# A change to a kernel

A Trainium2 kernel in raw Bass. Each change is traced through the code before it is run; then its result is given, and at the end why.

## The inputs

From the reference program:

~~~python
D_MODEL = 1024
BATCH = 1
SEQ = 1024
DEPTH = 2
DEC_BATCH = 1
DEC_SEQ = 64
PAST_LEN = 256
CHUNK = 64
Q_BLOCK = 128
N_EVEN = (DEPTH + 1) // 2
N_ODD = DEPTH // 2
HEAD_DIM = 64
H_A = 4
DK_A = HEAD_DIM
DV_A = 2 * HEAD_DIM
H_B = 8
DK_B = HEAD_DIM
H_C = D_MODEL // HEAD_DIM
C_PAST_CHUNKS = 8
C_BAND_PAST = C_PAST_CHUNKS * CHUNK
REL_CLIP = 256
D_FF = 4 * D_MODEL
NORM_EPS = 1e-6
A_QK = H_A * 2 * DK_A
A_V = H_A * DV_A
B_QK = H_B * DK_B
D_IN_EVEN = 2 * A_QK + A_V + 3 * B_QK + H_B
D_MIX = A_V + B_QK
NEG_INF = -1e30
kernel_name = 'hybrid_streaming_encoder_step'
_drawn_inputs = setup_inputs
def setup_inputs(seed: int = 0) -> dict:
    key = jax.random.key(seed)
    ks = jax.random.split(key, 32)
    def nrm(k, shape, scale=1.0):
        return scale * jax.random.normal(k, shape, jnp.float32)
    w_c = min(C_BAND_PAST, PAST_LEN)
    return {
        'x_prompt': nrm(ks[0], (BATCH, SEQ, D_MODEL)),
        'x_sample': nrm(ks[1], (DEC_BATCH, DEC_SEQ, D_MODEL)),
        'cache_a_k': nrm(ks[2], (N_EVEN, DEC_BATCH, PAST_LEN, H_A, 2 * DK_A)),
        'cache_a_v': nrm(ks[3], (N_EVEN, DEC_BATCH, PAST_LEN, H_A, DV_A)),
        'cache_b_k': nrm(ks[4], (N_EVEN, DEC_BATCH, PAST_LEN, H_B, DK_B)),
        'cache_b_v': nrm(ks[5], (N_EVEN, DEC_BATCH, PAST_LEN, H_B, DK_B)),
        'cache_b_logf': jax.nn.log_sigmoid(2.0 + nrm(ks[6], (N_EVEN, DEC_BATCH, PAST_LEN, H_B), 0.5)),
        'cache_c_k': nrm(ks[7], (N_ODD, DEC_BATCH, w_c, H_C, HEAD_DIM)),
        'cache_c_v': nrm(ks[8], (N_ODD, DEC_BATCH, w_c, H_C, HEAD_DIM)),
        'w_in_even': nrm(ks[9], (N_EVEN, D_MODEL, D_IN_EVEN), D_MODEL ** -0.5),
        'b_forget': 2.0 + nrm(ks[10], (N_EVEN, H_B), 0.1),
        'lam_q1': nrm(ks[11], (N_EVEN, DK_A), 0.1),
        'lam_k1': nrm(ks[12], (N_EVEN, DK_A), 0.1),
        'lam_q2': nrm(ks[13], (N_EVEN, DK_A), 0.1),
        'lam_k2': nrm(ks[14], (N_EVEN, DK_A), 0.1),
        'subln_g': 1.0 + nrm(ks[15], (N_EVEN, DV_A), 0.05),
        'w_out_even': nrm(ks[16], (N_EVEN, D_MIX, D_MODEL), D_MIX ** -0.5),
        'w_in_odd': nrm(ks[17], (N_ODD, D_MODEL, 3 * D_MODEL), D_MODEL ** -0.5),
        'rel_bias': nrm(ks[18], (N_ODD, H_C, 2 * REL_CLIP + 1), 0.5),
        'w_out_odd': nrm(ks[19], (N_ODD, D_MODEL, D_MODEL), D_MODEL ** -0.5),
        'g_pre_mix': 1.0 + nrm(ks[20], (DEPTH, D_MODEL), 0.05),
        'g_post_mix': 1.0 + nrm(ks[21], (DEPTH, D_MODEL), 0.05),
        'g_pre_ffn': 1.0 + nrm(ks[22], (DEPTH, D_MODEL), 0.05),
        'g_post_ffn': 1.0 + nrm(ks[23], (DEPTH, D_MODEL), 0.05),
        'w_ffn_up': nrm(ks[24], (DEPTH, D_MODEL, D_FF), D_MODEL ** -0.5),
        'w_ffn_down': nrm(ks[25], (DEPTH, D_FF, D_MODEL), D_FF ** -0.5),
    }
def setup_inputs(seed=0):
    import zlib
    import numpy as np
    out = dict(_drawn_inputs(seed))
    spreads = {}
    factors = {}
    for name, (base, spread) in spreads.items():
        noise = np.random.default_rng([zlib.crc32(name.encode()), seed]).standard_normal(out[name].shape)
        drawn = base * np.exp(spread * noise) if base else spread * noise
        out[name] = __import__('jax').numpy.asarray(drawn.astype(out[name].dtype))
    for name, factor in factors.items():
        out[name] = (out[name] * factor).astype(out[name].dtype)
    return out
~~~

## The kernel

This version passes the check below. Parts that the changes do not touch are left out, as marked.

~~~python
import concourse.bass as bass
from concourse import mybir
from contextlib import ExitStack, contextmanager
P = 128
D_MODEL, D_FF = 1024, 4096
KT_D = D_MODEL // P
N_PROMPT, N_SAMPLE, N_CACHE = 1024, 64, 256
TOK = N_PROMPT + N_SAMPLE
CHUNKS = [(0, 384), (384, 384), (768, 320)]
GROUPS = 8
FF_GROUPS = 8
KCOLS = N_PROMPT + N_CACHE + N_SAMPLE
QCOLS = TOK + 64
C_BAND = 640
SAMPLE = 8
ORDER = [7, 6, 5, 4, 3, 2, 1, SAMPLE, 0]
S_AT = [24, 18, 12, 8, 4, 0, 0, 0, 0]
NEG = -1e30
EPS = 1e-6
# ... lines 20 to 30 left out
    first = SAMPLE if b == SAMPLE else k0 // P
# ... lines 32 to 34 left out
        self.what, self.block, self.m, self.tiles, self.engine = what, block, m, tiles, engine
# ... lines 36 to 58 left out
        u.bank = n % 2
        u.prev = flat[n - 2] if n >= 2 else None
    return slots, flat, count
USES = {k: bank_uses(k) for k in "ABC"}
class Section:
    def __init__(self, kind, layer, reps, per, units=0, att="", g0=0, proj=False, f=0, last=False, nxt=0):
        self.kind, self.layer, self.reps, self.per = kind, layer, reps, per
        self.units = units
        self.att, self.g0, self.proj = att, g0, proj
        self.f, self.last, self.nxt = f, last, nxt
        self.base, self.unit, self.loaded = {}, 0, 0
    def at(self, i, name, k=0):
        v = self.base.get(name, 0) + k
        return v if self.reps == 1 else i * self.per.get(name, 0) + v
# ... lines 73 to 76 left out
STAGE = [0, 1, 2, 0]
def stage_loads(units):
    return {f"ld{s}": 16 * sum(STAGE[u] == s for u in units) for s in range(3)}
def add(*counts):
# ... lines 81 to 86 left out
def make_sections():
# ... lines 88 to 102 left out
    for layer in (0, 1):
# ... lines 104 to 113 left out
        for f, reps in ((0, 1), (1, FF_GROUPS - 2), (FF_GROUPS - 1, 1)):
            last = f == FF_GROUPS - 1
# ... lines 116 to 118 left out
    base, unit, loaded = add(dict(whi=4, wlo=4), quad, {name: 1 for name in FROM_ONE}), 0, 4
    for s in out:
# ... lines 121 to 123 left out
        base = add(base, {name: v * s.reps for name, v in s.per.items()})
# ... lines 125 to 127 left out
def section(kind, layer, last=False):
    return next(s for s in SECTIONS if s.kind == kind and s.layer == layer and (not last or s.last))
NORMS = {0: dict(pre=("pre_mix", 0)), 1: dict(post=("post_mix", 0), pre=("pre_ffn", 0)),
         2: dict(post=("post_ffn", 0), pre=("pre_mix", 1)), 3: dict(post=("post_mix", 1), pre=("pre_ffn", 1)),
         4: dict(post=("post_ffn", 1))}
JOBS = [(n, c, part) for n in range(5) for c in range(3) for part in ("post", "pre") if part in NORMS[n]]
GAINS = [(which, layer) for which in ("pre_mix", "post_mix", "pre_ffn", "post_ffn") for layer in (0, 1)]
# ... lines 135 to 142 stand in the diff
LAST_TICK = 4 * 2 + 6
# ... lines 144 to 149 stand in the diff
    f32, f32r, bf16 = mybir.dt.float32, mybir.dt.float32r, mybir.dt.bfloat16
    ALU, ACT, AX = mybir.AluOpType, mybir.ActivationFunctionType, mybir.AxisListType
    ctx = ExitStack()
    with ctx:
        spot = [-(-nc.sbuf_base // 32) * 32]
        def place(name, offset, shape, dt=f32, size=4):
            for n in shape[1:]:
                size *= n
            assert offset + size <= nc.sbuf_usable_end, (name, offset, size)
            return nc.alloc_sbuf_tensor_at(name, shape, dt, offset=offset), offset + -(-size // 32) * 32
        def own(name, shape, dt=f32, size=4):
            t, spot[0] = place(name, spot[0], shape, dt, size)
            return t
        XH, XL = own("XH", [P, 8 * TOK], f32r), own("XL", [P, 8 * TOK], f32r)
# ... lines 164 to 166 left out
        ident, ones = own("ident", [P, P]), own("ones", [P, P])
        identb, trib = own("identb", [P, P], bf16, 2), own("trib", [P, P], bf16, 2)
        G = own("G", [P, 8 * KT_D])
        subg, bF, nlam = own("subg", [P, 1]), own("bF", [8, 1]), own("nlam", [P, 1])
        halfpow = own("halfpow", [P, 3])
        ST, RS = own("ST", [P, 3]), own("RS", [P, 3])
# ... lines 173 to 175 left out
        r, xb = spot[0], 8 * TOK * 4
        XRES, _ = place("XRES", r, [P, 8 * TOK])
        U, _ = place("U", r, [P, 8 * TOK], f32r)
        ACC, z = place("ACC", r + xb, [P, 8 * TOK])
        QT, z1 = place("QT", z, [P, TOK])
        KT, z1 = place("KT", z1, [P, KCOLS])
# ... lines 182 to 190 stand in the diff
        Kh, a = place("Kh", a, [P, KCOLS], f32r)
        Kl, a = place("Kl", a, [P, KCOLS], f32r)
        V, a = place("V", a, [P, 11, P])
        BIAS, a = place("BIAS", a, [P, 2, KCOLS])
        f0 = a
        PR, a = place("PR", a, [P, 2, 2, N_PROMPT])
        PT, a = place("PT", a, [P, 2, 8, P])
        OT, a = place("OT", a, [P, TOK])
        ON, a = place("ON", a, [P, P])
        assert a <= z
        ZF, f1 = place("ZF", f0, [8, KCOLS])
        FA, f1 = place("FA", f1, [8, KCOLS])
        LF, f1 = place("LF", f1, [8, KCOLS])
        NC, f1 = place("NC", f1, [8, KCOLS])
        ZZ, f1 = place("ZZ", f1, [8, KCOLS])
# ... lines 206 to 210 left out
        x_scr = [nc.dram_tensor(f"x_scr{n}", (P, 8 * TOK), f32).ap() for n in range(3)]
        o_scr = nc.dram_tensor("o_scr", (GROUPS, P, TOK), f32).ap()
# ... lines 213 to 215 left out
        ps = ctx.enter_context(nc.psum_tensor("ps", [P, 8, 512], f32))
        def semaphore(name):
            return ctx.enter_context(nc.semaphore("s_" + name))
        names = ("D evA evD "
# ... lines 220 to 223 left out
                 "ms rs on2 "
                 "ost os0 os1 ohi olo "
                 "uhi um uu").split()
# ... lines 227 to 233 stand in the diff
            if not isinstance(value, int) or value > 0:
                eng.wait_ge(sem[name], value)
        @contextmanager
# ... lines 237 to 242 left out
        def ct(buf, c, k, n=1):
            o, w = CHUNKS[c]
            return buf[:, 8 * o + k * w:8 * o + (k + n) * w]
        def gain(which, k):
            j = KT_D * GAINS.index(which) + k
            return G[:, j:j + 1]
# ... lines 249 to 255 left out
        def transposed(use, bank):
            rows = [P if use.what == "V" and t != SAMPLE + 2 else N_SAMPLE if use.what == "V" else t[1] for t in use.tiles]
            first = use.tiles[0] if use.what == "V" else use.tiles[0][0] // P
            buf = V[:, :, :] if use.what == "V" else PT[:, use.m, :, :]
            full = sum(n == P for n in rows)
            out = []
            if full:
                out.append((buf[:, first:first + full, :].rearrange("p t q -> p (t q)"), bank[:, 0:full * P]))
            if full < len(rows):
                last = use.tiles[-1] if use.what == "V" else first + full
                out.append((buf[0:N_SAMPLE, last, :], bank[0:N_SAMPLE, full * P:(full + 1) * P]))
            return out
        @block.sync
        def _(sp):
            def load_unit(sec, i, k, u, prev):
                n = sec.pick(i, sec.loaded + k, sec.per["wlo"])
                wait(sp, "wlo", sec.pick(i, sec.loaded + k - prev + 1, sec.per["wlo"]))
                sp.dma_start(WS[STAGE[u]][:, :], w_in[n, :, :]).then_inc(sem[f"ld{STAGE[u]}"], 16)
# ... lines 274 to 284 stand in the diff
            sp.wait_ge(sem["rel"], 3)
            sp.dma_start(rel_t.ap(), RB1[:, :]).then_inc(sem["rels"], 16)
            sp.wait_ge(sem["rels"], 16)
            sp.dma_start(toep_scr, bass.AP(rel_t, P - 1, [[768, 16], [-1, P], [1, C_BAND]])).then_inc(sem["toep"], 16)
            for sec in SECTIONS:
                if sec.kind == "T0":
                    wait(sp, "uu", sec.at(None, "uu"))
# ... lines 292 to 363 left out
        def _(pool):
            def lo_unit(sec, i, k, u):
                pool.wait_ge(sem["whi"], sec.pick(i, sec.loaded + k + 1, sec.per["wlo"]))
                pool.tensor_tensor(WL[u][:, :], WS[STAGE[u]][:, :], WH[u][:, :].bitcast(f32), ALU.subtract)\
                    .then_inc(sem["wlo"], 1)
            def norm(n, c, what):
                o, w = CHUNKS[c]
                cols = slice(8 * o, 8 * (o + w))
                if what == "post_load" and n in (2, 4):
                    pool.wait_ge(sem["D"], section("FF", n // 2 - 1, True).at(None, "D", 12 + 8 * (c + 1)))
                    pool.wait_ge(sem[f"xst{c}"], 16 * (n - 1))
                    pool.dma_start(ct(XRES, c, 0, 8), x_scr[n - 2][:, cols]).then_inc(sem[f"xl{c}"], 16)
                elif what in ("post_pow", "pre_pow"):
                    j = JOBS.index((n, c, what[:-4]))
                    pool.wait_ge(sem["st"], j + 1)
                    full = w // P
                    ins = pool.tensor_tensor(RS[:, 0:full], ST[:, 0:full], halfpow[:, 0:full], ALU.pow)
                    if w % P:
                        h = w % P
                        ins = pool.tensor_tensor(RS[0:h, full:full + 1], ST[0:h, full:full + 1], halfpow[0:h, 0:1], ALU.pow)
                    ins.then_inc(sem["pw"], 1)
                elif what == "post_x":
                    j = nth_of(n, c, "post")
                    pool.wait_ge(sem["xs"], j + 1)
                    pool.wait_ge(sem[f"xl{c}"], 16 * (n + 1))
                    pool.tensor_tensor(ct(XRES, c, 5, 3), ct(XRES, c, 5, 3), ct(ACC, c, 5, 3), ALU.add).then_inc(sem["xuP"], 1)
                    pool.wait_ge(sem["xuP"], j + 1)
                    pool.wait_ge(sem["xuD"], j + 1)
                    dst = y_out if n == 4 else x_scr[n - 1]
                    pool.dma_start(dst[:, cols], ct(XRES, c, 0, 8)).then_inc(sem[f"xst{c}"], 16)
                elif what == "pre_lo":
                    j = nth_of(n, c, "pre")
                    pool.wait_ge(sem["hh"], j + 1)
                    pool.tensor_tensor(ct(XL, c, 4, 4), ct(ACC, c, 4, 4), ct(XH, c, 4, 4).bitcast(f32), ALU.subtract)\
                        .then_inc(sem["hlP"], 1)
                    if n in (1, 3):
                        pool.wait_ge(sem["hlP"], j + 1)
                        pool.wait_ge(sem["hlD"], j + 1)
                        pool.memset(ct(ACC, c, 0, 8), 0.0).then_inc(sem["az"], 1)
# ... lines 403 to 421 stand in the diff
                        if s >= 6:
                            lo_unit(sec, None, s - 6, s - 6)
                        if sec.layer == 1:
                            norm_at(2, NORM_ON + s)
                elif sec.kind == "ATT":
                    if sec.g0 % GROUPS == 0:
                        norms_over(pool, sec)
                        pool.memset(Qh[:, TOK:QCOLS].bitcast(f32), 0.0).then_inc(sem["pad"], 1)
                        pool.memset(Ql[:, TOK:QCOLS].bitcast(f32), 0.0).then_inc(sem["pad"], 1)
                    with runs(pool, sec) as i:
# ... lines 432 to 443 left out
                        if not sec.proj:
                            lo_unit(sec, i, 0, 3)
                            for o in range(8):
                                pool.wait_ge(sem["ohi"], sec.at(i, "ohi", o + 1))
                                src = (QT, VT)[o % 2] if o < 7 else OT
                                for c, (t0, w) in enumerate(CHUNKS):
                                    ins = pool.tensor_tensor(ct(XL, c, o), src[:, t0:t0 + w], ct(XH, c, o).bitcast(f32), ALU.subtract)
                                ins.then_inc(sem["olo"], 1)
                elif sec.kind == "OUT":
                    n = 1 + 2 * sec.layer
                    pool.wait_ge(sem["D"], sec.at(None, "D", 1))
                    for c, (t0, w) in enumerate(CHUNKS):
                        if n == 3:
                            pool.wait_ge(sem[f"xst{c}"], 32)
# ... lines 458 to 463 stand in the diff
                else:
                    with runs(pool, sec) as i:
                        for t in range(12):
                            if t >= 8:
                                lo_unit(sec, i, t - 8, t - 8)
# ... lines 469 to 474 stand in the diff
                                norm_at(2 + 2 * sec.layer, t - 3)
                    if sec.last and sec.layer == 1:
                        for tick in range(NORM_ON, LAST_TICK + 1):
                            norm_at(4, tick)
        @block.scalar
        def _(act):
            def hi_unit(sec, i, k, u, uses, release):
                st = STAGE[u]
                act.wait_ge(sem[f"ld{st}"], sec.at(i, f"ld{st}", 16 * uses))
                wait(act, "D", release)
# ... lines 485 to 513 stand in the diff
                if u == 0:
                    act.activation(QT[:, t0:t0 + w], bank[:, 0:w], ACT.Copy, scale=0.125).then_inc(sem["evA"], 1)
                elif u == 1 and c < 2:
                    act.copy(KT[:, t0:t0 + w], bank[:, 0:w]).then_inc(sem["evA"], 1)
                elif u == 1:
                    act.copy(KT[:, t0:N_PROMPT], bank[:, 0:N_PROMPT - t0])
                    act.copy(KT[:, N_PROMPT + N_CACHE:], bank[:, N_PROMPT - t0:w]).then_inc(sem["evA"], 1)
                else:
                    act.copy(VT[:, t0:t0 + w], bank[:, 0:w]).then_inc(sem["evA"], 1)
            first = Section("START", 0, 1, {})
            act.nop().then_inc(sem["xA"], 1)
            for u in range(3):
# ... lines 526 to 534 stand in the diff
            act.copy(RB1[:, 0:383], RB0[:, 512:513].to_broadcast([16, 383])).then_inc(sem["rel"], 1)
            act.wait_ge(sem["const"], 96)
            act.wait_ge(sem["rels"], 16)
            for sec in SECTIONS:
                if sec.kind == "T0":
# ... lines 540 to 545 stand in the diff
                            norm_at(2, NORM_ON + s)
                    if sec.layer == 0:
                        for c, (t0, w) in enumerate(CHUNKS):
                            act.wait_ge(sem["D"], 10 + c)
                            act.activation(ZF[:, t0:t0 + w], ps[0:8, (9 + c) % 2, 0:w], ACT.Identity, bias=bF[:, 0:1])\
                                .then_inc(sem["evA"], 1)
# ... lines 552 to 554 left out
                        act.activation(FA[:, 0:TOK], FA[:, 0:TOK], ACT.Exp, scale=-1.0).then_inc(sem["fexp"], 1)
                        act.wait_ge(sem["fexp"], 1)
                        act.activation(FA[:, 0:TOK], FA[:, 0:TOK], ACT.Ln, bias=1.0).then_inc(sem["flog"], 1)
                elif sec.kind == "ATT":
# ... lines 559 to 562 left out
                    with runs(act, sec) as i:
                        def empty(use):
# ... lines 565 to 574 left out
                            for dst, src in transposed(use, bank):
                                ins = act.copy(dst, src)
# ... lines 577 to 594 left out
                        def output_hi(o):
# ... lines 596 to 600 left out
                            src = (QT, VT)[o % 2] if o < 7 else OT
                            for c, (t0, w) in enumerate(CHUNKS):
                                ins = act.copy(ct(XH, c, o), src[:, t0:t0 + w])
                            ins.then_inc(sem["ohi"], 1)
                        wait(act, "S", sec.at(i, "S"))
                        act.wait_ge(sem["evA"], sec.at(i, "evA"))
# ... lines 607 to 611 left out
                        for s in range(11):
# ... lines 613 to 629 left out
                            if sec.proj and s < 9:
                                empty_dense(s)
                                if s >= 6:
                                    hi_unit(sec, i, s - 6, s - 6, 1, sec.at(i, "D", s + 1))
                            if not sec.proj and 1 <= s < 8:
                                output_hi(s - 1)
                        if not sec.proj:
                            output_hi(7)
                elif sec.kind == "OUT":
                    for t in range(24):
# ... lines 640 to 645 stand in the diff
                            hi_unit(sec, None, 4 * q + u, u, uses, sec.at(None, "D", t + 1))
                        norm_at(1 + 2 * sec.layer, t - 15)
                else:
                    with runs(act, sec) as i:
                        for t in range(12):
                            c, u = t // 4, t % 4
                            w = CHUNKS[c][1]
# ... lines 653 to 655 left out
                            act.activation(TU[:, t % 2, 0:w], ps[:, t % 6, 0:w], ACT.Relu).then_inc(sem["evA"], 1)
                            act.wait_ge(sem["evA"], sec.at(i, "evA", t + 1))
                            if sec.f == 0:
                                act.wait_ge(sem[f"xst{c}"], 16 * (1 + 2 * sec.layer))
                            act.activation(ct(U, c, u), TU[:, t % 2, 0:w], ACT.Square).then_inc(sem["uhi"], 1)
                            if c == 2:
                                hi_unit(sec, i, u, u, 2 if u == 3 else 1, sec.at(i, "D", t + 1))
# ... lines 663 to 669 stand in the diff
                            if sec.last:
                                norm_at(2 + 2 * sec.layer, t - 3)
                    if sec.last and sec.layer == 1:
                        for tick in range(NORM_ON, LAST_TICK + 1):
                            norm_at(4, tick)
        @block.vector
        def _(dve):
            def norm(n, c, what):
                part, step = what.split("_")
                w = CHUNKS[c][1]
# ... lines 680 to 698 stand in the diff
                    for q in range(full + (h > 0)):
                        v = P if q < full else h
                        ins = dve.tensor_scalar(DG[0:v, q * P:q * P + v], ident[0:v, 0:v], RS[0:v, q:q + 1], None, ALU.mult)
                    ins.then_inc(sem["dg"], 1)
                elif step in ("x", "h"):
                    src = ACC if step == "x" else XRES
                    dve.wait_ge(sem["rb"], j + 1)
                    if step == "h" and n:
                        dve.wait_ge(sem["xuP"], nth_of(n, c, "post") + 1)
# ... lines 708 to 714 stand in the diff
                        ins.then_inc(sem["xs"], 1)
                        dve.wait_ge(sem["xs"], nth_of(n, c, "post") + 1)
                        dve.wait_ge(sem[f"xl{c}"], 16 * (n + 1))
                        dve.tensor_tensor(ct(XRES, c, 0, 5), ct(XRES, c, 0, 5), ct(ACC, c, 0, 5), ALU.add).then_inc(sem["xuD"], 1)
                elif step == "lo":
                    dve.wait_ge(sem["hh"], nth_of(n, c, "pre") + 1)
                    dve.tensor_tensor(ct(XL, c, 0, 4), ct(ACC, c, 0, 4), ct(XH, c, 0, 4).bitcast(f32), ALU.subtract)\
                        .then_inc(sem["hlD"], 1)
            def norm_at(n, tick):
                for c, what in norm_pieces("dve", n, tick):
                    norm(n, c, what)
            for name in ("ttr", "xD"):
# ... lines 727 to 735 stand in the diff
                    for k in range(2):
                        dve.tensor_tensor_reduce(out=LQ[:, 2 * k, :], in0=LQ[:, 2 * k, :], in1=LQ[:, 2 * k + 1, :],
                                                 scale=1.0, scalar=0.0, op0=ALU.mult, op1=ALU.add,
                                                 accum_out=LP[:, k:k + 1]).then_inc(sem["lamdot"], 1)
                    dve.wait_ge(sem["evA"], 12)
                    dve.scalar_tensor_tensor(out=FA[:, 0:TOK], in0=ZF[:, 0:TOK], scalar=-1.0, in1=ZF[:, 0:TOK],
                                             op0=ALU.mult, op1=ALU.max).then_inc(sem["fabs"], 1)
# ... lines 743 to 746 left out
                    dve.tensor_scalar(nlam[:, :], nlam[:, :], -LAM_INIT, None, ALU.add).then_inc(sem["lam"], 1)
                    dve.wait_ge(sem["flog"], 1)
                    for t0, t1, to in ((0, N_PROMPT, 0), (N_PROMPT, TOK, N_PROMPT + N_CACHE)):
# ... lines 750 to 759 left out
                elif sec.kind == "ATT":
# ... lines 761 to 765 left out
                    with runs(dve, sec) as i:
# ... lines 767 to 769 left out
                            dve.wait_ge(sem["S"], sec.at(i, "S", 2 * s + m + 1))
# ... lines 771 to 777 left out
                        def set_free(s):
                            if s < 2:
                                wait(dve, "xpe", sec.at(i, "xpe"))
                            else:
                                last = [use for use in USES[kind][1] if use.what == "T" and use.block == ORDER[s - 2]][-1]
                                dve.wait_ge(sem["xpe"], sec.at(i, "xpe", last.n + 1))
                        def empty(use, s):
                            dve.wait_ge(sem["xpe"], sec.at(i, "xpe", use.n + 1))
                            bank = ps[:, 6 + use.bank, :]
                            if use.what != "PV":
                                for dst, src in transposed(use, bank):
                                    ins = dve.tensor_copy(dst, src)
                                ins.then_inc(sem["xD"], 1)
# ... lines 791 to 793 left out
                            if kind != "A":
                                dve.tensor_scalar(ON[:, 0:64], bank[:, 0:64], RI[:, q:q + 1], None, ALU.mult)
                                dve.tensor_scalar(ON[:, 64:P], bank[:, 64:P], RI[:, q + 1:q + 2], None, ALU.mult).then_inc(sem["xD"], 1)
# ... lines 797 to 803 stand in the diff
                            dve.wait_ge(sem["ex"], sec.at(i, "ex", 2 * s + 2))
                            dve.reciprocal(RI[:, q:q + 2], L[:, q:q + 2]).then_inc(sem["ri"], 1)
                            if kind == "A":
                                dve.wait_ge(sem["ri"], sec.at(i, "ri", s + 1))
                                dve.scalar_tensor_tensor(out=CS[:, s % 2:s % 2 + 1], in0=L[:, q:q + 1], scalar=RI[:, q + 1:q + 2],
                                                         in1=nlam[:, 0:1], op0=ALU.mult, op1=ALU.mult).then_inc(sem["cs"], 1)
                                dve.wait_ge(sem["cs"], sec.at(i, "cs", s + 1))
                                dve.scalar_tensor_tensor(out=PR[:, s % 2, 0, 0:n], in0=PR[:, s % 2, 1, 0:n], scalar=CS[:, s % 2:s % 2 + 1],
                                                         in1=PR[:, s % 2, 0, 0:n], op0=ALU.mult, op1=ALU.add).then_inc(sem["comb"], 1)
                        def normed(k):
                            dve.wait_ge(sem["rs"], sec.at(i, "rs", k + 1))
                            dve.tensor_scalar(ON[:, :], ON[:, :], RSO[:, k % 2:k % 2 + 1], None, ALU.mult).then_inc(sem["on2"], 1)
                        dve.wait_ge(sem["qkhi"], sec.at(i, "qkhi", 1))
                        dve.tensor_tensor(Ql[:, 0:TOK], QT[:, :], Qh[:, 0:TOK].bitcast(f32), ALU.subtract).then_inc(sem["qklo"], 1)
# ... lines 818 to 820 left out
                        if kind == "C":
                            for m in range(2):
                                dve.memset(BIAS[0:64, m, C_BAND - 64:C_BAND], NEG)
                                ins = dve.memset(BIAS[64:P, m, 0:64], NEG)
# ... lines 825 to 850 left out
                elif sec.kind == "FF":
                    with runs(dve, sec) as i:
# ... lines 853 to 855 left out
                            dve.wait_ge(sem["evA"], sec.at(i, "evA", t + 1))
# ... lines 857 to 863 left out
                        for t in range(12):
                            c, u = t // 4, t % 4
                            w = CHUNKS[c][1]
                            for v in (2 * t, 2 * t + 1):
                                dve.wait_ge(sem["D"], sec.at(i, "D", 12 + v + 1))
                                if sec.f == 0:
                                    dve.wait_ge(sem["az"], 3 * sec.layer + c + 1)
                                else:
                                    dve.wait_ge(sem["evD"], sec.at(i, "evD", v + 1 - 24))
                                acc = ct(ACC, c, 2 * u + v % 2)
                                dve.tensor_tensor(acc, ps[:, v % 6, 0:w], acc, ALU.add).then_inc(sem["evD"], 1)
                            if sec.last:
                                norm_at(2 + 2 * sec.layer, t - 3)
                    if sec.last and sec.layer == 1:
                        for tick in range(NORM_ON, LAST_TICK + 1):
                            norm_at(4, tick)
        @block.tensor
        def _(pe):
            def norm(n, c, what):
# ... lines 883 to 902 stand in the diff
                    norm(n, c, what)
            def product(bank, w, c, slot, k, m, src, tiles, lo):
                t, p = m // 3, m % 3
                wt = (WH, WH, WL)[p][slot][:, (k + t) * P:(k + t + 1) * P]
                xt = ct((src, lo[0], src)[p], c, t + (0, lo[1], 0)[p])
                return pe.matmul(bank[:, 0:w], wt, xt, start=m == 0, stop=m == 3 * tiles - 1, skip_group_check=False)
            def step(bank, c, slot):
                for m in range(N_MM):
                    ins = product(bank, CHUNKS[c][1], c, slot, 0, m, XH, KT_D, (XL, 0))
                ins.then_inc(sem["D"], 1)
            def weights(sec, i, u):
                per = {"ATT": 3, "FF": 8}.get(sec.kind, 0)
                pe.wait_ge(sem["wlo"], sec.pick(i, sec.unit + u + 1, per))
            def h_ready(n, c):
                pe.wait_ge(sem["hlD"], nth_of(n, c, "pre") + 1)
                pe.wait_ge(sem["hlP"], nth_of(n, c, "pre") + 1)
# ... lines 919 to 927 stand in the diff
                        c, u = (s // 3, s % 3) if s < 9 else (s - 9, 3)
                        if s >= 2:
                            pe.wait_ge(sem["evA"], sec.at(None, "evA", s - 1))
                        else:
                            wait(pe, "evD", sec.at(None, "evD", s - 5))
                        if c == 0:
                            weights(sec, None, u)
                        if u == 0:
                            h_ready(2 * sec.layer, c)
# ... lines 937 to 942 stand in the diff
                        pe.wait_ge(sem["pad"], 2 * (sec.layer + 1))
                        pe.wait_ge(sem["hs"], nth_of(2 * sec.layer, 2, "pre") + 1)
                    with runs(pe, sec) as i:
                        def scores(s, m):
                            q0, k0, n, _ = block_of(kind, ORDER[s])
                            wait(pe, "ttr", sec.at(i, "ttr", 2 * (s - 1) + m + 1 if s else 0))
# ... lines 949 to 951 left out
                            for b, o in enumerate(range(0, n, 512)):
                                w = min(512, n - o)
                                out = ps[:, 2 + 2 * m + b, :]
# ... lines 955 to 960 left out
                                ins = pe.matmul(out[:, 0:w], Ql[rows, q], Kh[rows, k], start=False, stop=True)
                            ins.then_inc(sem["S"], 1)
                        def use_bank(use, s):
# ... lines 964 to 970 left out
                            if use.what == "V":
                                pe.wait_ge(sem["evA"], sec.at(i, "evA"))
                                for k, t in enumerate(use.tiles):
                                    t0, v = (t * P, P) if t < 8 else (N_PROMPT, N_SAMPLE)
                                    ins = pe.transpose(bank[0:v, k * P:(k + 1) * P], VT[:, t0:t0 + v], ident[:, :])
                            elif use.what == "T":
                                k, st = s - 1, (s - 1) % 2
# ... lines 978 to 981 left out
                                for n, (o, v, _) in enumerate(use.tiles):
                                    ins = pe.transpose(bank[0:v, n * P:(n + 1) * P], PR[:, st, use.m, o:o + v], ident[:, :])
                            elif use.what == "OT":
# ... lines 985 to 990 left out
                                ins = pe.transpose(bank[:, 0:P], ON[:, :], ident[:, :])
                            else:
# ... lines 993 to 998 left out
                                for m in range(1 if kind == "A" else 2):
                                    f = slice(0, P) if kind == "A" else slice(64 * m, 64 * m + 64)
                                    for n, (o, v, t) in enumerate(use.tiles):
                                        ins = pe.matmul(bank[:, f], PT[0:v, m, o // P, :], V[0:v, t, f],
                                                        start=n == 0, stop=n == len(use.tiles) - 1)
                            ins.then_inc(sem["xpe"], 1)
                        for s in range(11):
                            uses = USES[kind][0][s]
                            last = 23 if s and S_AT[min(s, 8)] < 12 else 10
# ... lines 1008 to 1013 left out
                                    pe.wait_ge(sem["evA"], sec.at(i, "evA"))
                                elif s >= 2:
                                    pe.wait_ge(sem["evA"], sec.at(i, "evA", s - 1))
                                if c == 0:
                                    weights(sec, i, u)
                            for m in range(N_MM + 1):
# ... lines 1020 to 1025 left out
                                if s < 9 and sec.proj and m < N_MM:
                                    ins = product(ps[:, s % 2, :], CHUNKS[c][1], c, u, 0, m, XH, KT_D, (XL, 0))
# ... lines 1028 to 1030 left out
                    pe.wait_ge(sem["evA"], sec.at(None, "evA"))
# ... lines 1032 to 1036 left out
                            pe.wait_ge(sem["evA"], sec.at(None, "evA", t - 5))
# ... lines 1038 to 1046 left out
                                pe.wait_ge(sem["evA"], sec.at(i, "evA", t - 5))
                            else:
                                pe.wait_ge(sem["evD"], sec.at(i, "evD", t - 5))
# ... lines 1050 to 1064 left out
                                    pe.wait_ge(sem["evA"], sec.at(i, "evA", 7 + v))
                                else:
                                    pe.wait_ge(sem["evD"], sec.at(i, "evD", v - 5))
# ... lines 1068 to 1121 left out
        bf_in=a["b_forget"][0].reshape(8, 1), lam_in=np.concatenate([a[n] for n in ("lam_q1", "lam_k1", "lam_q2", "lam_k2")]),
        kcache=kcache, vcache=vcache, logf_cache=a["cache_b_logf"][0, 0].T, alibi=alibi, rel_bias=a["rel_bias"][0],
        ident_in=np.eye(P, dtype=np.float32), identb_in=np.eye(P).astype(ml_dtypes.bfloat16), tri_in=causal)
# ... lines 1125 to 1150 left out
~~~

## The check

Each version is built for the chip and then run in the instruction-level simulator with its race detector on. The run must end, and the outputs must be finite and agree with the reference within bounds. A version can fail by a data race, a semaphore race, a deadlock, NaN or inf, wrong values, a read of memory that it has not written, or a refusal by the build. The simulator fills memory that was never written with NaN and refuses most reads of bytes that still belong to an earlier tile. The race detector takes semaphore waits and drains, with what follows from them, as order. Queue order serves between TensorE's matmuls and transposes, except in the row-tile case below; on another engine it does not order a compute instruction's write after an earlier compute instruction's read, whatever the distance. It also counts as data races, when nothing orders them, two engines on one PSUM bank and 32-partition quadrant, reads included; two matmuls from different row tiles of one tiling mode into one bank and quadrant; and two Pool instructions in which different Q7 cores both read or both write the same 16 partitions, the cores being counted from each operand's start partition. A wait on an engine's compute instruction covers its earlier compute instructions. Most reads of SBUF or PSUM bytes last written under another tensor's name are refused, padding included.

## Change 1, to the kernel above

~~~diff
--- before.py
+++ after.py
@@ -135,8 +135,8 @@
 def nth_of(n, c, part):
     return [j for j in JOBS if j[2] == part].index((n, c, part))
 PLAN = {
-    "act": [(0, "post_sq"), (3, "pre_sq"), (6, "pre_hi")],
-    "dve": [(0, "post_red"), (1, "post_diag"), (2, "post_x"), (3, "pre_red"), (4, "pre_diag"), (5, "pre_h"), (6, "pre_lo")],
+    "act": [(2, "pre_sq"), (5, "pre_hi")],
+    "dve": [(1, "post_diag"), (2, "post_x"), (3, "pre_red"), (4, "pre_diag"), (5, "pre_h"), (6, "pre_lo")],
     "pe": [(1, "post_stat"), (2, "post_bc"), (4, "pre_stat"), (5, "pre_bc")],
     "pool": [(0, "post_load"), (1, "post_pow"), (2, "post_x"), (4, "pre_pow"), (6, "pre_lo")],
 }
@@ -144,6 +144,11 @@
 def norm_pieces(engine, n, tick):
     return [(c, what) for c in range(3) for at, what in PLAN[engine]
             if 4 * c + at == tick and what.split("_")[0] in NORMS[n]]
+SQUARES = 3 * KT_D
+def square_of(n, t):
+    if n % 2:
+        return t % 12 // 4, t % 4 == 0 and t < 12
+    return t // KT_D, t % KT_D == 0
 NORM_ON = 9
 def build_program(nc, x_in, w_in, gains_in, subg_in, bf_in, lam_in, kcache, vcache, logf_cache, alibi, rel_bias,
                   ident_in, identb_in, tri_in, y_out, k_out, v_out, logf_out, vband_out):
@@ -182,9 +187,9 @@
         VT, z1 = place("VT", z1, [P, TOK])
         TU, z2 = place("TU", z, [P, 2, 384])
         TS, _ = place("TS", z2, [P, 2, 384])
-        SQ, z1 = place("SQ", z1, [P, 4 * 384])
-        PSa, z1 = place("PSa", z1, [P, 384])
-        PSb, z1 = place("PSb", z1, [P, 384])
+        SQ, z1 = place("SQ", z1, [P, 2, 384])
+        PSO, z1 = place("PSO", z1, [P, TOK])
+        PSX, z1 = place("PSX", z1, [P, 384])
         DG, z1 = place("DG", z1, [P, 384])
         Qh, a = place("Qh", r, [P, QCOLS], f32r)
         Ql, a = place("Ql", a, [P, QCOLS], f32r)
@@ -227,7 +232,7 @@
         sem = {n: semaphore(n) for n in names}
         sem.update({n: semaphore(n) for n in (
             "xl0 xl1 xl2 xst0 xst1 xst2 "
-            "sq red ps sta st pw dg rb xs xuD xuP hs hh hlD hlP az").split()})
+            "sqo sum sqx ps sta st pw dg rb xs xuD xuP hs hh hlD hlP az").split()})
         sem.update({n: semaphore(n) for n in "const pad ones fabs fexp flog fl flogf fscan fst lamdot lamexp lam rbias rel rels toep vb".split()})
         block = ctx.enter_context(nc.Block())
         def wait(eng, name, value):
@@ -274,11 +279,11 @@
             def load_quad(sec, i, k, units=4):
                 for u in range(units):
                     load_unit(sec, i, k + u, u, (1, 4, 4, 3)[u])
+            for dst, src in ((ident, ident_in), (identb, identb_in), (trib, tri_in), (G, gains_in), (subg, subg_in), (bF, bf_in)):
+                sp.dma_start(dst[:, :], src).then_inc(sem["const"], 16)
             for u in range(3):
                 sp.dma_start(WS[u][:, :], w_in[u, :, :]).then_inc(sem[f"ld{u}"], 16)
             sp.dma_start(RB0[:, :], rel_bias).then_inc(sem["rbias"], 16)
-            for dst, src in ((ident, ident_in), (identb, identb_in), (trib, tri_in), (G, gains_in), (subg, subg_in), (bF, bf_in)):
-                sp.dma_start(dst[:, :], src).then_inc(sem["const"], 16)
             sp.wait_ge(sem["wlo"], 1)
             sp.dma_start(WS[0][:, :], w_in[3, :, :]).then_inc(sem["ld0"], 16)
             sp.dma_start(vband_out, vcache[8:16, :, :, :]).then_inc(sem["vb"], 16)
@@ -403,19 +408,28 @@
             def norm_at(n, tick):
                 for c, what in norm_pieces("pool", n, tick):
                     norm(n, c, what)
+            def sum_square(n, t):
+                c, first = square_of(n, t)
+                o, w = CHUNKS[c]
+                pool.wait_ge(sem["sqo"], SQUARES * (n - 1) + t + 1)
+                if first:
+                    pool.tensor_copy(PSO[:, o:o + w], SQ[:, t % 2, 0:w]).then_inc(sem["sum"], 1)
+                else:
+                    pool.wait_ge(sem["sum"], SQUARES * (n - 1) + t)
+                    pool.tensor_tensor(PSO[:, o:o + w], PSO[:, o:o + w], SQ[:, t % 2, 0:w], ALU.add).then_inc(sem["sum"], 1)
             first = Section("START", 0, 1, dict(wlo=4))
             for c, (o, w) in enumerate(CHUNKS):
                 pool.dma_start(ct(XRES, c, 0, 8), x_in[:, 8 * o:8 * (o + w)]).then_inc(sem[f"xl{c}"], 16)
             pool.memset(ones[:, :], 1.0).then_inc(sem["ones"], 1)
             pool.memset(halfpow[:, :], -0.5).then_inc(sem["ones"], 1)
             pool.wait_ge(sem["ones"], 2)
-            lo_unit(first, None, 0, 0)
+            for u in range(3):
+                lo_unit(first, None, u, u)
             for c in range(3):
                 norm(0, c, "pre_pow")
                 norm(0, c, "pre_lo")
-                if c == 0:
-                    for u in (1, 2, 3):
-                        lo_unit(first, None, u, u)
+                if c == 1:
+                    lo_unit(first, None, 3, 3)
             for sec in SECTIONS:
                 if sec.kind == "T0":
                     for s in range(9):
@@ -458,6 +472,7 @@
                         src = x_in if n == 1 else x_scr[1]
                         pool.dma_start(ct(XRES, c, 0, 8), src[:, 8 * t0:8 * (t0 + w)]).then_inc(sem[f"xl{c}"], 16)
                     for t in range(24):
+                        sum_square(n, t)
                         if t % 12 >= 8:
                             lo_unit(sec, None, 4 * (t // 12) + t % 4, t % 4)
                         norm_at(n, t - 15)
@@ -469,6 +484,9 @@
                             if sec.f == 0:
                                 norm_at(1 + 2 * sec.layer, NORM_ON + t)
                         for t in range(12):
+                            if sec.last:
+                                sum_square(2 + 2 * sec.layer, 2 * t)
+                                sum_square(2 + 2 * sec.layer, 2 * t + 1)
                             if t >= 8 and t - 8 < sec.nxt:
                                 lo_unit(sec, i, 4 + t - 8, t - 8)
                             if sec.last:
@@ -485,29 +503,22 @@
                 act.copy(WH[u][:, :], WS[st][:, :]).then_inc(sem["whi"], 1)
             def norm(n, c, what):
                 w = CHUNKS[c][1]
-                if what in ("post_sq", "pre_sq"):
-                    part = what[:-3]
-                    j = JOBS.index((n, c, part))
-                    if part == "pre":
-                        if n == 0:
-                            act.wait_ge(sem[f"xl{c}"], 16)
-                        else:
-                            act.wait_ge(sem["xuD"], nth_of(n, c, "post") + 1)
-                            act.wait_ge(sem["xuP"], nth_of(n, c, "post") + 1)
-                    elif n in (1, 3):
-                        act.wait_ge(sem["evA"], section("OUT", n // 2).at(None, "evA", 12 + 4 * (c + 1)))
+                if what == "pre_sq":
+                    if n == 0:
+                        act.wait_ge(sem[f"xl{c}"], 16)
                     else:
-                        act.wait_ge(sem["evD"], section("FF", n // 2 - 1, True).at(None, "evD", 8 * (c + 1)))
-                    for h in range(2):
-                        wait(act, "red", 2 * j + h)
-                        act.activation(SQ[:, 0:4 * w], ct(ACC if part == "post" else XRES, c, 4 * h, 4), ACT.Square)\
-                            .then_inc(sem["sq"], 1)
+                        act.wait_ge(sem["xuD"], nth_of(n, c, "post") + 1)
+                        act.wait_ge(sem["xuP"], nth_of(n, c, "post") + 1)
+                    act.activation(ct(ACC, c, 0, 8), ct(XRES, c, 0, 8), ACT.Square).then_inc(sem["sqx"], 1)
                 elif what == "pre_hi":
                     act.wait_ge(sem["hs"], nth_of(n, c, "pre") + 1)
                     act.copy(ct(XH, c, 0, 8), ct(ACC, c, 0, 8)).then_inc(sem["hh"], 1)
             def norm_at(n, tick):
                 for c, what in norm_pieces("act", n, tick):
                     norm(n, c, what)
+            def square(n, t, src):
+                wait(act, "sum", SQUARES * (n - 1) + t - 1)
+                return act.activation(SQ[:, t % 2, 0:CHUNKS[square_of(n, t)[0]][1]], src, ACT.Square)
             def empty_qkv(s, bank):
                 c, u = s // 3, s % 3
                 t0, w = CHUNKS[c]
@@ -526,9 +537,8 @@
                 hi_unit(first, None, u, u, 1, 0)
             for c in range(3):
                 norm(0, c, "pre_sq")
-                norm(0, c, "pre_hi")
-                if c == 0:
-                    hi_unit(first, None, 3, 3, 2, 0)
+            norm(0, 0, "pre_hi")
+            hi_unit(first, None, 3, 3, 2, 0)
             act.wait_ge(sem["rbias"], 16)
             act.copy(RB1[:, 383:767], RB0[:, 129:513][:, ::-1]).then_inc(sem["rel"], 1)
             act.copy(RB1[:, 767:768], RB0[:, 128:129]).then_inc(sem["rel"], 1)
@@ -540,6 +550,8 @@
                     for s in range(9):
                         act.wait_ge(sem["D"], sec.at(None, "D", s + 1))
                         empty_qkv(s, ps[:, s % 2, :])
+                        if sec.layer == 0 and s in (0, 2):
+                            norm(0, 1 + s // 2, "pre_hi")
                         if s >= 6:
                             hi_unit(sec, None, s - 6, s - 6, 1, sec.at(None, "D", s + 1))
                         if sec.layer == 1:
@@ -640,6 +652,7 @@
                         q, c, u = t // 12, t % 12 // 4, t % 4
                         w = CHUNKS[c][1]
                         act.wait_ge(sem["D"], sec.at(None, "D", t + 1))
+                        square(1 + 2 * sec.layer, t, ps[:, t % 6, 0:w]).then_inc(sem["sqo"], 1)
                         act.copy(ct(ACC, c, 4 * q + u), ps[:, t % 6, 0:w]).then_inc(sem["evA"], 1)
                         if c == 2:
                             uses = (2 if STAGE[u] == 0 else 1) * q + (2 if u == 3 else 1)
@@ -663,7 +676,10 @@
                             if sec.f == 0:
                                 norm_at(1 + 2 * sec.layer, NORM_ON + t)
                         for t in range(12):
-                            u = t % 4
+                            c, u = t // 4, t % 4
+                            for v in (2 * t, 2 * t + 1) if sec.last else ():
+                                act.wait_ge(sem["evD"], sec.at(i, "evD", v + 1))
+                                square(2 + 2 * sec.layer, v, ct(ACC, c, v % 8)).then_inc(sem["sqo"], 1)
                             if t >= 8 and u < sec.nxt:
                                 uses = {0: 3, 3: 4}.get(u, 2)
                                 hi_unit(sec, i, 4 + u, u, uses, sec.at(i, "D", 12 + 2 * (t + 1)))
@@ -680,19 +696,16 @@
                 j = JOBS.index((n, c, "pre" if step == "lo" else part))
                 if step == "red":
                     wait(dve, "sta", j)
-                    for h, buf in enumerate((PSa, PSb)):
-                        dve.wait_ge(sem["sq"], 2 * j + h + 1)
-                        dve.tensor_reduce(buf[:, 0:w], SQ[:, 0:4 * w].rearrange("p (k w) -> p w k", k=4), AX.X, ALU.add)\
-                            .then_inc(sem["red"], 1)
-                    dve.wait_ge(sem["red"], 2 * j + 2)
-                    dve.tensor_tensor(PSa[:, 0:w], PSa[:, 0:w], PSb[:, 0:w], ALU.add).then_inc(sem["ps"], 1)
+                    dve.wait_ge(sem["sqx"], nth_of(n, c, "pre") + 1)
+                    dve.tensor_reduce(PSX[:, 0:w], ct(ACC, c, 0, 8).rearrange("p (k w) -> p w k", k=8), AX.X, ALU.add)\
+                        .then_inc(sem["ps"], 1)
                 elif step == "diag":
                     full, h = w // P, w % P
                     dve.wait_ge(sem["sta"], j + 1)
                     wait(dve, "pw", j)
-                    ins = dve.tensor_scalar(ST[:, 0:full], ps[:, 6, 0:full], 1.0 / D_MODEL, EPS, ALU.mult, ALU.add)
+                    ins = dve.tensor_scalar(ST[:, 0:full], ps[:, 6 + j % 2, 0:full], 1.0 / D_MODEL, EPS, ALU.mult, ALU.add)
                     if h:
-                        ins = dve.tensor_scalar(ST[0:h, full:full + 1], ps[0:h, 6, full:full + 1], 1.0 / D_MODEL, EPS, ALU.mult, ALU.add)
+                        ins = dve.tensor_scalar(ST[0:h, full:full + 1], ps[0:h, 6 + j % 2, full:full + 1], 1.0 / D_MODEL, EPS, ALU.mult, ALU.add)
                     ins.then_inc(sem["st"], 1)
                     dve.wait_ge(sem["pw"], j + 1)
                     wait(dve, "rb", j)
@@ -708,7 +721,7 @@
                         dve.wait_ge(sem["xuD"], nth_of(n, c, "post") + 1)
                     for k in range(KT_D):
                         ins = dve.scalar_tensor_tensor(out=ct(ACC, c, k), in0=ct(src, c, k), scalar=gain(NORMS[n][part], k),
-                                                       in1=ps[:, 7, 0:w], op0=ALU.mult, op1=ALU.mult)
+                                                       in1=ps[:, 6 + j % 2, 0:w], op0=ALU.mult, op1=ALU.mult)
                     if step == "h":
                         ins.then_inc(sem["hs"], 1)
                     else:
@@ -727,9 +740,9 @@
                 dve.nop().then_inc(sem[name], 1)
             dve.wait_ge(sem["const"], 96)
             dve.tensor_scalar(subg[:, :], subg[:, :], 1.0 - LAM_INIT, None, ALU.mult).then_inc(sem["lam"], 1)
-            for c in range(3):
-                for what in ("pre_red", "pre_diag", "pre_h", "pre_lo"):
-                    norm(0, c, what)
+            for c, what in ((0, "red"), (1, "red"), (0, "diag"), (0, "h"), (2, "red"), (0, "lo"),
+                            (1, "diag"), (1, "h"), (1, "lo"), (2, "diag"), (2, "h"), (2, "lo")):
+                norm(0, c, "pre_" + what)
             for sec in SECTIONS:
                 if sec.kind == "T0" and sec.layer == 0:
                     dve.wait_ge(sem["fl"], 80)
@@ -797,7 +810,7 @@
                                 return
                             dve.tensor_scalar(ON[:, :], bank[:, 0:P], RI[:, q:q + 1], None, ALU.mult).then_inc(sem["xD"], 1)
                             dve.wait_ge(sem["xD"], sec.at(i, "xD", use.nth))
-                            dve.tensor_tensor_reduce(out=SQ[:, 0:P], in0=ON[:, :], in1=ON[:, :], scale=1.0 / P, scalar=EPS,
+                            dve.tensor_tensor_reduce(out=SQ[:, 0, 0:P], in0=ON[:, :], in1=ON[:, :], scale=1.0 / P, scalar=EPS,
                                                      op0=ALU.mult, op1=ALU.add, accum_out=MS[:, k % 2:k % 2 + 1]).then_inc(sem["ms"], 1)
                         def sums(s):
                             q, n = 2 * (s % 2), block_of(kind, ORDER[s])[2]
@@ -883,20 +896,24 @@
                 part, step = what.split("_")
                 w, j = CHUNKS[c][1], JOBS.index((n, c, part))
                 if step == "stat":
-                    pe.wait_ge(sem["ps"], j + 1)
-                    wait(pe, "st", j)
+                    if part == "post":
+                        src = PSO[:, CHUNKS[c][0]:CHUNKS[c][0] + w]
+                        pe.wait_ge(sem["sum"], SQUARES * (n - 1) + (12 + 4 * (c + 1) if n % 2 else 8 * (c + 1)))
+                    else:
+                        src = PSX[:, 0:w]
+                        pe.wait_ge(sem["ps"], nth_of(n, c, "pre") + 1)
+                    if j >= 2:
+                        pn, pc, pp = JOBS[j - 2]
+                        pe.wait_ge(sem["xs" if pp == "post" else "hs"], nth_of(pn, pc, pp) + 1)
                     for q in range(-(-w // P)):
                         v = min(P, w - q * P)
-                        ins = pe.matmul(ps[0:v, 6, q:q + 1], PSa[:, q * P:q * P + v], ones[:, 0:1], start=True, stop=True)
+                        ins = pe.matmul(ps[0:v, 6 + j % 2, q:q + 1], src[:, q * P:q * P + v], ones[:, 0:1], start=True, stop=True)
                     ins.then_inc(sem["sta"], 1)
                 else:
                     pe.wait_ge(sem["dg"], j + 1)
-                    if j:
-                        pn, pc, pp = JOBS[j - 1]
-                        pe.wait_ge(sem["xs" if pp == "post" else "hs"], nth_of(pn, pc, pp) + 1)
                     for q in range(-(-w // P)):
                         v = min(P, w - q * P)
-                        ins = pe.matmul(ps[:, 7, q * P:q * P + v], ones[0:v, :], DG[0:v, q * P:q * P + v], start=True, stop=True)
+                        ins = pe.matmul(ps[:, 6 + j % 2, q * P:q * P + v], ones[0:v, :], DG[0:v, q * P:q * P + v], start=True, stop=True)
                     ins.then_inc(sem["rb"], 1)
             def norm_at(n, tick):
                 for c, what in norm_pieces("pe", n, tick):
@@ -919,9 +936,9 @@
             for name in ("S", "xpe"):
                 pe.nop().then_inc(sem[name], 1)
             pe.wait_ge(sem["ones"], 2)
-            for c in range(3):
-                norm(0, c, "pre_stat")
-                norm(0, c, "pre_bc")
+            norm(0, 0, "pre_stat")
+            norm(0, 0, "pre_bc")
+            norm(0, 1, "pre_stat")
             for sec in SECTIONS:
                 if sec.kind == "T0":
                     for s in range(3 * sec.units):
@@ -937,6 +954,8 @@
                         step(ps[:, s % 2, :], c, u)
                         if sec.layer == 1:
                             norm_at(2, NORM_ON + s)
+                        elif s < 3:
+                            norm(0, *((1, "pre_bc"), (2, "pre_stat"), (2, "pre_bc"))[s])
                 elif sec.kind == "ATT":
                     kind = sec.att
                     if sec.g0 % GROUPS == 0:
~~~

### Trace

1. Hunks in order.
 - PLAN drops ACT `post_sq` and DVE `post_red`; `pre_sq` moves from tick 3 to 2 and `pre_hi` from 6 to 5.
 - `SQUARES` = 24 and `square_of` are added.
 - SQ becomes [P,2,384]; PSO [P,TOK] and PSX [P,384] replace PSa and PSb.
 - Semaphores `sq` and `red` go; `sqo`, `sum` and `sqx` come.
 - SP issues its constant loads earlier.
 - Pool gains `sum_square`, and its start units are reordered.
 - ACT gains `square` in OUT and the last FF. `pre_sq` writes ACC, and `pre_hi` of chunks 1 and 2 of norm 0 moves into T0.
 - DVE reduces ACC into PSX, and its norm 0 order is interleaved.
 - PE uses bank 6+j%2 for both stat and broadcast, with new waits, and T0 carries the rest of norm 0.

2. Space: the old buffers before DG take 6144+1536+1536 = 9216 bytes. The new ones take 3072+4352+1536 = 8960. The layout shrinks, and TU/TS (6144 bytes from z) end below SQ at z+14080. One more semaphore exists than before; the unseen name list cannot be counted here.

3. SQ slots. ACT waits `SQUARES * (n - 1) + t - 1` on `sum`. At n=1, t=0 and 1 need nothing. t=2 needs sum 1, which is the read of t=0 from slot 0. At n=2, t=0 needs 23, covering t=22 of n=1, and t=1 needs 24. At n=4, t=23 needs 72+22 = 94, covering t=21. DVE's `out=SQ[:, 0, 0:P]` in attention A precedes square(1,0) through the projection inputs and `act.wait_ge(sem["D"], ...)`. Slots are safe.

4. PSO sums. For odd n, t=0, 4 and 8 copy; t=12 adds to chunk 0 after sum ≥ 12. For even n, t=0, 8 and 16 copy. Each add waits on the preceding `sum`, so Pool never relies on queue order. PE's thresholds are 16, 20, 24 for odd n and 8, 16, 24 for even n: exactly the last addend of each chunk. The n=2 copy follows the PE read of n=1: evD in the last FF comes after DVE's n=1 diag waits on `sta`. The operands are SBUF fp32, which Pool can access.

5. Does `sqo` guard ACC? In OUT, `square(...).then_inc(sem["sqo"], 1)` precedes `act.copy(ct(ACC...` of the same t, and the old wait `evA ... 12 + 4 * (c + 1)` is gone. DVE's `post_x` reads ACC after `rb` only. Chunk 0 needs the copy of t=15. Pool at t=16 does `sum_square(n, 16)`, waiting sqo 17, before `norm_at(n, 1)` runs `post_pow`. Square 16 is behind copy 15 on ACT, and DVE waits `pw`. Chunk 1 needs copy 19, and `post_pow` falls at t=20, after sqo 21. So two chunks are ordered.

6. Chunk 2 is different: copy 23 has no later square in OUT. Tick 9 (`post_diag`) and tick 10 (`post_x`) run in FF f=0 at t=0 and t=1. DVE's FF loop prints `dve.wait_ge(sem["evA"], sec.at(i, "evA", t + 1))`. At t=0 that waits for an ACT Relu issued after copy 23, and a wait on a compute instruction covers that engine's earlier compute instructions. `post_x` at t=1 is therefore behind copy 23 wherever in the body the norm call sits. Bank reuse in OUT stays on the copy's evA, which also covers the square's read.

7. Last FF. Square v reads `ct(ACC, c, v % 8)`; v = 2t or 2t+1 gives 2u+v%2, the block DVE added, after evD v+1. DVE's `post_x` overwrites ACC chunk c only after rb, dg, sta, sum ≥ 8(c+1) and sqo, so after the squares.

8. `pre_sq` writes ACC chunk c. It waits `xuD` and `xuP`, the last reads of ACC there. DVE's reduce waits sqx. DVE's `pre_h` then overwrites what its own reduce read: the order runs ps → PE stat → sta → dg → rb, so it does not rest on the queue. PSX is rewritten only after `wait(dve, "sta", j)`, hence after the PE read of it.

9. PSUM banks. stat j and bc j share bank 6+j%2. DVE reads stat before dg, and bc waits dg j+1. stat j waits xs or hs of job j-2: j=2 waits hs ≥ 1 (bank 6), j=3 waits hs ≥ 2 (bank 7), j=21 waits xs of (3,2,post). A neighbouring job lies in the other bank, so no engine pair meets in a bank; the Trainium skill's PSUM page makes two engines on one bank and quadrant a collision. Each matmul has start=True and nothing accumulates, so cleared bits lose nothing. Attention's readers of banks 6 and 7 precede OUT's D through the projection inputs; layer starts wait `hs` of chunk 2.

10. Start-up order. DVE: red0, red1 (sta 1), diag0, h0, red2 (sta 2), lo0, diag1, h1, lo1, diag2, h2, lo2. PE: stat0, bc0, stat1, step s=0, bc1, s=1, stat2, s=2, bc2. red2's sta 2 comes from stat1, which needs only ps 2. s=0 needs hlD and hlP 1: ACT issues `norm(0, 0, "pre_hi")` before T0, and Pool reaches its chunk 0 `pre_lo`. ACT at s=0 does `pre_hi` of chunk 1 after hs 2, given by bc1 after step 0. At s=2 it needs hs 3, from bc2, which needs dg 3 and hence pw 3. Pool gets there past `lo_unit` 3 (whi 4, issued by ACT before T0). s=3 needs hlD/hlP 2 and s=6 needs 3. No cycle.

11. Does T0 now overlap anything of ACC? ZF to ZZ start at r+36352, which is ACC byte 1536. ACT writes ZF after D ≥ 10, and step 9 follows h_ready of chunk 2. DVE's own writes of FA to ZZ come behind `dve.wait_ge(sem["evA"], 12)`, hence behind D ≥ 10 and h_ready of chunk 2, which waits `hlD` of its own lo2. The SP loads counted by `fl` and the placement of RB0/RB1 are left out; no printed line shows them resting on the old order. ACT's `rels` wait before T0 fits RB1 lying apart from ACC.

12. Tick shift and stalls. In OUT at t=17 ACT squares and copies before `pre_sq`; Pool sums 17 and then runs `post_x`; DVE supplies xs. At tick 6 Pool and DVE both do chunk 0 `pre_lo` and then chunk 1 `post_x`, and ACT did `pre_hi` at tick 5, so ACT's `pre_sq` of chunk 1 is met. In the last FF DVE adds before its norm and ACT squares before its norm, so t=5, t=8 and t=9 resolve likewise. n=4 leaves ACT no pieces.

13. SP's reorder moves the DMAs counted by `const` ahead; the count 96 = 6·16 stands, and DVE waits it before the gains.

14. Weighing: the riskiest new access is DVE's `post_x` read of ACC chunk 2 after copy 23, closed by DVE's evA wait in the FF loop; next is the norm 0 interleave with T0, closed by h_ready and the hs/hh chain. The remaining risk is in unseen SP waits. The forecast is a pass.

Verdict before the run: it passes the check (chance of passing: 80 in 100).

### Result

The version passed the check.

## Why change 1 passed

A near version failed with a data race:

~~~text
PsumBankConflict: PSUM bank conflict (core 0): PE WRITE(ps) and the earlier Activation READ(ps) both use PSUM bank 0, partitions 0-31, and nothing orders them: the earlier instruction is Activation instruction #502 and engine PE is only synchronized with Activation instructions through #501.
Prior Instruction I-2375 : ACT Activation out=[dt.float32@SQ_89_set:[[768, 128], [1, 384]]] in=[dt.float32@ps_set:[[4096, 128], [1, 384]], 0, 1, 0] func=ActivationFunctionType.Square  update:S[s_sqo]++1
[cut]
~~~

From that version to this one:

~~~diff
--- before.py
+++ after.py
@@ -653,6 +653,6 @@
                         w = CHUNKS[c][1]
                         act.wait_ge(sem["D"], sec.at(None, "D", t + 1))
+                        square(1 + 2 * sec.layer, t, ps[:, t % 6, 0:w]).then_inc(sem["sqo"], 1)
                         act.copy(ct(ACC, c, 4 * q + u), ps[:, t % 6, 0:w]).then_inc(sem["evA"], 1)
-                        square(1 + 2 * sec.layer, t, ps[:, t % 6, 0:w]).then_inc(sem["sqo"], 1)
                         if c == 2:
                             uses = (2 if STAGE[u] == 0 else 1) * q + (2 if u == 3 else 1)
~~~

The tightest place is `ps[:, t % 6, 0:w]` in OUT, which ACT now reads twice: once in `square(...)` and once in `act.copy(...)`. PE takes a bank again six steps later behind `pe.wait_ge(sem["evA"], sec.at(None, "evA", t - 5))`: at t=6 it waits for one `evA` increment of the section, that of t=0, and writes bank 0.

In this version the square is issued first and the copy carries `evA`. The deciding rule is the check's own: a wait on an engine's compute instruction covers its earlier compute instructions. So `evA` of t also covers the square of t.

The near version issued the copy first. Its `evA` then said nothing of the square behind it, and the square's own increment, `sqo`, is awaited by Pool, not by the printed PE wait. The message fits: PE "is only synchronized with Activation instructions through #501", while the unordered read is #502, a `Square` from `ps` that updates `s_sqo`. That #501 is the copy, and which trip it was, are likely; the message does not print them. The PSUM page of the Trainium skill also makes a PE write beside a ScalarE read of one bank and quadrant a collision, reported as an error, not arbitrated.

The kernel before the change had only the copy reading this bank, so `evA` sufficed.

On a chip. No chip run of this version is shown, and a pass in the simulator leaves that open.

The trace in hindsight. The forecast was right. The deciding fact is the last sentence of step 6: "Bank reuse in OUT stays on the copy's evA, which also covers the square's read." It was given one sentence without a trip, and step 14 ranked other accesses as riskier. Step 11 rested on left-out lines for the loads counted by `fl` and the placement of RB0 and RB1, step 6 on a norm call in the FF loop that is not printed, and step 2 left the full semaphore list uncounted. The pass settles these for the simulator's check: the build accepted the program and no race or hang was reported.

To carry over. When a change adds a second reader of a PSUM bank on the same engine, check that the semaphore on which the bank's next writer waits is raised by the last reader or by a later compute instruction in that engine's order, not by one issued before it, or that another wait or a drain orders the two.
